# A change to a kernel

A Trainium2 kernel in Tile. Each change is traced through the code before it is run; then its result is given, and at the end why.

## The inputs

From the reference program:

~~~python
D_MODEL = 1024
BATCH = 1
SEQ = 1024
DEPTH = 1
DEC_BATCH = 1
DEC_SEQ = 1024
PAST_LEN = 128
D_ATTN = D_MODEL // 2
ATTN_HEAD_DIM = 64
ATTN_HEADS = D_ATTN // ATTN_HEAD_DIM
DILATED_BRANCHES = ((128, 1), (512, 4), (2048, 16))
REL_BUCKETS = 32
REL_MAX_DIST = 1024
D_SSD = D_MODEL - D_ATTN
SSD_HEAD_DIM = 64
SSD_HEADS = D_SSD // SSD_HEAD_DIM
SSD_GROUPS = 2
SSD_STATE = 128
SSD_CONV = 5
SSD_CHUNK = 128
D_FF = -(-8 * D_MODEL // (3 * 256)) * 256
D_IN_PROJ = 3 * D_ATTN + 2 * D_SSD + 2 * SSD_GROUPS * SSD_STATE + 2 * SSD_HEADS
DEEPNORM_ALPHA = (2 * DEPTH) ** 0.25
DEEPNORM_BETA = (8 * DEPTH) ** -0.25
NORM_EPS = 1e-5
kernel_name = 'hymba_ssd_dilated_encoder'
_first_inputs = setup_inputs
_narrow_inputs = setup_inputs
~~~

The reference program's inputs, by name, type and shape:

~~~text
x_prompt: float32 [1, 1024, 1024]
x_sample: float32 [1, 1024, 1024]
rel_bias: float32 [32, 8]
w_in: float32 [1, 1024, 3088]
conv_w: float32 [1, 5, 1024]
conv_b: float32 [1, 1024]
dt_bias_fwd: float32 [1, 8]
dt_bias_bwd: float32 [1, 8]
a_log_fwd: float32 [1, 8]
a_log_bwd: float32 [1, 8]
d_skip: float32 [1, 8]
attn_norm_g: float32 [1, 512]
ssd_norm_g: float32 [1, 512]
w_out: float32 [1, 1024, 1024]
ln1_g: float32 [1, 1024]
ln1_b: float32 [1, 1024]
w_gate: float32 [1, 1024, 2816]
w_up: float32 [1, 1024, 2816]
w_down: float32 [1, 2816, 1024]
ln2_g: float32 [1, 1024]
ln2_b: float32 [1, 1024]
~~~

## The kernel

This version passes the check below.

~~~python
import math
from contextlib import ExitStack, contextmanager
import numpy as np
import concourse.bass as bass
import concourse.tile as tile
from concourse import mybir
F32 = mybir.dt.float32
F32R = mybir.dt.float32r
I32 = mybir.dt.int32
AF = mybir.ActivationFunctionType
ALU = mybir.AluOpType
PSUM = bass.MemoryType.PSUM
DRAM = bass.MemoryType.DRAM
P = 128
S = 1024
D = 1024
H = 8
NT = S // P
NF = 2816 // P
ALPHA = 2 ** 0.25
EPS = 1e-5
BIG = 1e30
WT = 1088
def _bucket(rel):
    half, max_exact = 16, 8
    ret = (rel > 0).astype(np.int32) * half
    n = np.abs(rel)
    large = max_exact + (np.log(np.maximum(n, 1) / max_exact)
                         / math.log(1024 / max_exact) * (half - max_exact)).astype(np.int32)
    large = np.minimum(large, half - 1)
    return ret + np.where(n < max_exact, n, large)
def _constants():
    rel1 = np.arange(384) - 127 - 64
    d = np.arange(128) - 63
    rel2 = np.concatenate([4 * d + dl for dl in range(-3, 4)])
    rels = np.concatenate([rel1, 4 * rel2, 16 * d])
    onehot = (np.arange(32)[:, None] == _bucket(rels)[None, :]).astype(np.float32)
    out = np.concatenate([np.abs(rel1) > 64, np.abs(rel2) > 64])
    mask = np.broadcast_to(np.where(out, np.float32(BIG), np.float32(0)), (8, out.size)).copy()
    i = np.arange(P)
    sq = np.concatenate([i[:, None] == i[None, :], i[:, None] <= i[None, :],
                         i[:, None] >= i[None, :], np.ones((P, P), bool)], axis=1).astype(np.float32)
    return onehot, mask, sq
def _feature_chunks(w):
    k, n = w.shape
    return np.ascontiguousarray(w.reshape(k // P, P, n // P, P).transpose(2, 1, 0, 3))
def _column_units(w, cols):
    k, n = w.shape
    return np.ascontiguousarray(w.reshape(k // P, P, n // cols, cols).transpose(2, 1, 0, 3))
def _layout(inp):
    f = {}
    x = np.stack([np.asarray(inp["x_prompt"])[0], np.asarray(inp["x_sample"])[0]])
    f["xn"] = x.reshape(2, NT, P, D)
    f["xt"] = x.reshape(2, 2, 512, 8, P).transpose(0, 1, 4, 3, 2)
    w = np.asarray(inp["w_in"])[0]
    f["w_qk"] = _feature_chunks(w[:, 0:1024])
    f["w_xbc"] = _feature_chunks(w[:, 2048:3072])
    v1 = np.concatenate([w[:, 1280:1536], w[:, 3072:3088]], axis=1)
    f["w_v0"] = _column_units(w[:, 1024:1280], 256)
    f["w_v1"] = _column_units(v1, 272)
    f["w_z"] = _column_units(w[:, 1536:2048], 256)
    f["w_o"] = _column_units(np.asarray(inp["w_out"])[0], 256)
    f["w_g"] = _feature_chunks(np.asarray(inp["w_gate"])[0])
    f["w_u"] = _feature_chunks(np.asarray(inp["w_up"])[0])
    f["w_d"] = np.asarray(inp["w_down"])[0].reshape(NF, P, D)
    cw = np.concatenate([np.asarray(inp["conv_w"])[0], np.asarray(inp["conv_b"])], axis=0)
    f["convwb"] = cw.reshape(6, 8, P).transpose(2, 1, 0)
    f["dtp"] = np.concatenate([np.asarray(inp["dt_bias_fwd"])[0], np.asarray(inp["dt_bias_bwd"])[0],
                               np.asarray(inp["a_log_fwd"])[0], np.asarray(inp["a_log_bwd"])[0],
                               np.asarray(inp["d_skip"])[0]]).reshape(1, 40)
    f["g_att"] = np.asarray(inp["attn_norm_g"])[0].reshape(4, P).T
    f["g_ssd"] = np.asarray(inp["ssd_norm_g"])
    f["ln"] = np.stack([np.asarray(inp[n])[0] for n in ("ln1_g", "ln1_b", "ln2_g", "ln2_b")])
    f["relb"] = np.asarray(inp["rel_bias"])
    f["onehot"], f["bmask"], f["sq"] = _constants()
    return {n: np.ascontiguousarray(a) for n, a in f.items()}
class Layer:
    def __init__(self, tc, ins, outs, dbg):
        self.tc, self.nc, self.i, self.outs, self.dbg = tc, tc.nc, ins, outs, dbg
        self.n = 0
        self.streams = {}
    @contextmanager
    def stream(self, name, start):
        tc = self.tc
        old = tc.cur_priority
        tc.cur_priority = self.streams.get(name, start)
        yield
        self.streams[name] = tc.cur_priority
        tc.cur_priority = old
    def nm(self, s):
        self.n += 1
        return f"{s}_{self.n}"
    def bank(self, tag, shape=(P, 512)):
        return self.ps.tile(list(shape), F32, tag=tag, name=self.nm(tag))
    def t(self, pool, shape, tag, dtype=F32, bufs=None):
        kw = {} if bufs is None else {"bufs": bufs}
        return pool.tile(list(shape), dtype, tag=tag, name=self.nm(tag), **kw)
    def dump(self, name, ap, src):
        if self.dbg and name in self.dbg:
            self.nc.sync.dma_start(self.dbg[name] if ap is None else ap(self.dbg[name]), src)
    def split(self, hi, lo, raw, lo_engine):
        nc = self.nc
        nc.scalar.copy(hi, raw)
        lo_engine.tensor_tensor(lo, raw, hi.bitcast(F32), op=ALU.subtract)
    def weight(self, src, cols, eng=None):
        nc, n = self.nc, src.shape[1]
        raw = self.t(self.wp, [P, WT], "raw", bufs=3)
        hi = self.t(self.wp, [P, WT], "wsp", F32R)
        lo = self.t(self.wp, [P, WT], "wsp", F32R)
        v = lambda a: a[:, 0:n * cols].rearrange("p (a b) -> p a b", b=cols)
        nc.sync.dma_start(v(raw), src)
        self.split(hi[:, 0:n * cols], lo[:, 0:n * cols], raw[:, 0:n * cols], eng or nc.gpsimd)
        return v(hi), v(lo)
    def mm3(self, out, lhs, rhs, first, last):
        mm = self.nc.tensor.matmul
        mm(out, lhs[0], rhs[0], start=first, stop=False)
        mm(out, lhs[1], rhs[0], start=False, stop=False)
        mm(out, lhs[0], rhs[1], start=False, stop=last)
    def rsqrt(self, y, v, pool, n):
        ve = self.nc.vector
        s = self.t(pool, [P, n], "rs_i", I32, bufs=2)
        a = self.t(pool, [P, n], "rs_t", bufs=2)
        ve.tensor_scalar(s, v.bitcast(I32), 1, None, op0=ALU.logical_shift_right)
        ve.tensor_scalar(y.bitcast(I32), s, -1, 0x5F3759DF, op0=ALU.mult, op1=ALU.add)
        for _ in range(3):
            ve.tensor_tensor(a, y, y, op=ALU.mult)
            ve.scalar_tensor_tensor(a, a, -0.5, v, op0=ALU.mult, op1=ALU.mult)
            ve.scalar_tensor_tensor(y, a, 1.5, y, op0=ALU.add, op1=ALU.mult)
    def setup(self):
        nc, i, c = self.nc, self.i, self.cp
        sq = self.t(c, [P, 4 * P], "sq")
        nc.sync.dma_start(sq, i["sq"])
        self.ident, self.low, self.upp, self.ones = (sq[:, k * P:(k + 1) * P] for k in range(4))
        cw = self.t(c, [P, 8, 6], "convwb")
        nc.sync.dma_start(cw, i["convwb"])
        nc.vector.tensor_scalar(cw, cw, 0.5, None, op0=ALU.mult)
        self.cw = cw
        dtp = self.t(c, [P, 40], "dtp")
        nc.sync.dma_start(dtp, i["dtp"][0].partition_broadcast(P))
        self.dtp = dtp
        nc.scalar.activation(dtp[:, 16:32], dtp[:, 16:32], AF.Exp)
        ga = self.t(c, [P, 4], "gatt")
        nc.sync.dma_start(ga, i["g_att"])
        self.ga = ga
        gs = self.t(c, [P, 512], "gssd")
        nc.sync.dma_start(gs, i["g_ssd"][0].partition_broadcast(P))
        self.gs = gs
    def bias_tables(self):
        nc, i = self.nc, self.i
        self.tabD = self.dr.tile([P, H, 3, 256], F32, tag="tabD", name="tabD")
        d1 = self.dr.tile([H, P * 384], F32, tag="d1", name="d1")
        d2 = self.dr.tile([H, 7, 64 * P], F32, tag="d2", name="d2")
        with self.tc.tile_pool(name="tables", bufs=1) as p:
            rb = self.t(p, [32, H], "rb")
            nc.sync.dma_start(rb, i["relb"])
            oh = self.t(p, [32, 1408], "oh")
            nc.sync.dma_start(oh, i["onehot"])
            mk = self.t(p, [H, 1280], "mk")
            nc.sync.dma_start(mk, i["bmask"])
            tv = self.t(p, [H, 1408], "tv")
            for a in range(0, 1408, 512):
                b = min(a + 512, 1408)
                ps = self.bank("L")
                nc.tensor.matmul(ps[0:H, 0:b - a], rb, oh[:, a:b], start=True, stop=True)
                nc.vector.tensor_scalar(tv[:, a:b], ps[0:H, 0:b - a], -1.0, None, op0=ALU.mult)
            nc.vector.tensor_tensor(tv[:, 0:1280], tv[:, 0:1280], mk, op=ALU.add)
            n2 = tv[:, 384 + 3 * P:384 + 4 * P]
            n3 = tv[:, 1280:1408]
            mn = self.t(p, [H, P], "mn")
            e2 = self.t(p, [H, P], "e2")
            e3 = self.t(p, [H, P], "e3")
            nc.vector.tensor_tensor(mn, n2, n3, op=ALU.min)
            nc.vector.tensor_tensor(e2, mn, n2, op=ALU.subtract)
            nc.vector.tensor_tensor(e3, mn, n3, op=ALU.subtract)
            nc.scalar.activation(e2, e2, AF.Exp)
            nc.scalar.activation(e3, e3, AF.Exp)
            nc.vector.tensor_tensor(e2, e2, e3, op=ALU.add)
            nc.scalar.activation(e2, e2, AF.Ln)
            nc.vector.tensor_tensor(n2, mn, e2, op=ALU.subtract)
            nc.sync.dma_start(d1.rearrange("h (c k) -> h c k", k=384),
                              tv[:, 0:384].unsqueeze(1).broadcast_to([H, P, 384]))
            for k in range(7):
                nc.sync.dma_start(d2[:, k].rearrange("h (c k) -> h c k", k=P),
                                  tv[:, 384 + k * P:384 + (k + 1) * P].unsqueeze(1).broadcast_to([H, 64, P]))
        nc.sync.dma_start(self.tabD[:, :, 0, :],
                          d1[:, 127:127 + P * 383].rearrange("h (q r) -> q h r", r=383)[:, :, 0:256])
        for cp in range(2):
            for cq in range(2):
                for ck in range(4):
                    dl = ck - (2 * cp + cq) + 3
                    nc.sync.dma_start(
                        self.tabD[cq * 64:cq * 64 + 64, :, 1 + cp, ck * 64:ck * 64 + 64],
                        d2[:, dl, 63:63 + 64 * 127].rearrange("h (j r) -> j h r", r=127)[:, :, 0:64])
    def load_x(self, s):
        nc = self.nc
        self.x = []
        for h in range(2):
            hi = self.t(self.act, [P, 8, 512], "act", F32R)
            lo = self.t(self.act, [P, 8, 512], "act", F32R)
            for k in range(0, 8, 2):
                raw = self.t(self.wp, [P, WT], "raw", bufs=3)
                r = raw[:, 0:1024].rearrange("p (a b) -> p a b", b=512)
                nc.sync.dma_start(r, self.i["xt"][s, h, :, k:k + 2])
                self.split(hi[:, k:k + 2], lo[:, k:k + 2], r, nc.vector)
            self.x.append((hi, lo))
    def proj_feature(self, src, evac):
        w = self.weight(src, P)
        for h in range(2):
            ps = self.bank("mm")
            for k in range(8):
                self.mm3(ps, [a[:, k] for a in w], [a[:, k] for a in self.x[h]], k == 0, k == 7)
            evac(h, ps)
    def proj_token(self, src, cols, evac):
        w = [self.weight(src[:, 4 * a:4 * a + 4], cols) for a in range(2)]
        for T in range(NT):
            ps = self.bank("mm")[:, 0:cols]
            sl = slice((T % 4) * P, (T % 4) * P + P)
            for k in range(8):
                self.mm3(ps, [a[:, k, sl] for a in self.x[T // 4]],
                         [a[:, k % 4] for a in w[k // 4]], k == 0, k == 7)
            evac(T, ps)
    def proj_v(self, s, u):
        nc = self.nc
        def evac(T, ps):
            vs = self.t(self.sm, [P, 256], "vs", bufs=2)
            nc.scalar.copy(vs, ps[:, 0:256])
            nc.sync.dma_start(self.vD[T * P:(T + 1) * P, u * 256:u * 256 + 256], vs)
            if u == 1:
                nc.vector.tensor_tensor(self.dt[:, :, T, :], ps[:, 256:272].rearrange("p (d h) -> p d h", h=H),
                                        self.dtp[:, 0:16].rearrange("p (d h) -> p d h", h=H), op=ALU.add)
        src = self.i["w_v%d" % u][0]
        self.proj_token(src, 256 + 16 * u, evac)
    def conv_chunk(self, ci, p):
        nc = self.nc
        raw = self.t(p, [P, S + 4], "craw", bufs=2)
        nc.gpsimd.memset(raw[:, 0:2], 0.0)
        nc.gpsimd.memset(raw[:, S + 2:S + 4], 0.0)
        self.proj_feature(self.i["w_xbc"][ci],
                          lambda h, ps: nc.scalar.copy(raw[:, 2 + 512 * h:514 + 512 * h], ps))
        w = lambda k: self.cw[:, ci, k:k + 1]
        acc = self.t(p, [P, S], "cacc", bufs=2)
        nc.vector.tensor_scalar(acc, raw[:, 0:S], w(0), w(5), op0=ALU.mult, op1=ALU.add)
        for k in range(1, 5):
            nc.vector.scalar_tensor_tensor(acc, raw[:, k:k + S], w(k), acc, op0=ALU.mult, op1=ALU.add)
        th = self.t(p, [P, S], "cth", bufs=2)
        nc.scalar.activation(th, acc, AF.Tanh)
        dst = th if ci < 4 else self.bct[:, ci - 4]
        nc.vector.scalar_tensor_tensor(dst, th, 1.0, acc, op0=ALU.add, op1=ALU.mult)
        if ci < 6:
            for a in range(2):
                ps = self.bank("PT")
                for T in range(4):
                    nc.tensor.transpose(ps[:, T * P:(T + 1) * P],
                                        dst[:, (4 * a + T) * P:(4 * a + T + 1) * P], self.ident)
                out = self.xtok[:, 4 * a:4 * a + 4, ci * P:(ci + 1) * P] if ci < 4 else \
                    self.btok[:, 4 * a:4 * a + 4, (ci - 4) * P:(ci - 3) * P]
                nc.scalar.copy(out, ps.rearrange("p (a b) -> p a b", b=P))
    def ssd_scalars(self, p):
        nc, ve, ac = self.nc, self.nc.vector, self.nc.scalar
        fl = lambda a: a.rearrange("p d c h -> p (d c h)")
        sh = [P, 2, NT, H]
        mk = lambda n: self.t(p, sh, n)
        dt = self.dt
        e, z, w, r = mk("sp_e"), mk("sp_z"), mk("sp_w"), mk("sp_r")
        x = fl(dt)
        ac.activation(fl(e), x, AF.Abs)
        ac.activation(fl(e), fl(e), AF.Exp, scale=-1.0)
        ve.tensor_scalar(fl(r), fl(e), 2.0, None, op0=ALU.add)
        ve.reciprocal(fl(r), fl(r))
        ve.tensor_tensor(fl(z), fl(e), fl(r), op=ALU.mult)
        ve.tensor_tensor(fl(w), fl(z), fl(z), op=ALU.mult)
        ve.tensor_scalar(fl(r), fl(w), 2.0 / 19, None, op0=ALU.mult)
        for n in range(17, 1, -2):
            ve.scalar_tensor_tensor(fl(r), fl(r), 2.0 / n, fl(w), op0=ALU.add, op1=ALU.mult)
        ve.scalar_tensor_tensor(fl(r), fl(r), 2.0, fl(z), op0=ALU.add, op1=ALU.mult)
        ve.scalar_tensor_tensor(fl(dt), x, 0.0, fl(r), op0=ALU.max, op1=ALU.add)
        da, cum, ws, cd, ec = e, mk("cum"), mk("ws"), mk("cd"), mk("ec")
        for d in range(2):
            ve.tensor_tensor(da[:, d], dt[:, d],
                             self.dtp[:, 16 + 8 * d:24 + 8 * d].unsqueeze(1).broadcast_to([P, NT, H]), op=ALU.mult)
        ps = self.bank("L")
        nc.tensor.matmul(ps[:, 0:64], self.low, da[:, 0].rearrange("p c h -> p (c h)"), start=True, stop=True)
        nc.tensor.matmul(ps[:, 64:128], self.upp, da[:, 1].rearrange("p c h -> p (c h)"), start=True, stop=True)
        nc.tensor.matmul(ps[:, 128:256], self.ones, fl(da), start=True, stop=True)
        ve.tensor_copy(fl(cum), ps[:, 0:128])
        ac.activation(fl(cd), ps[:, 128:256], AF.Exp, scale=-1.0)
        ac.activation(fl(ec), fl(cum), AF.Exp, scale=-1.0)
        ve.tensor_tensor(fl(ws), ps[:, 128:256], fl(cum), op=ALU.subtract)
        ve.tensor_scalar(fl(ws), fl(ws), 0.0, None, op0=ALU.max)
        ac.activation(fl(ws), fl(ws), AF.Exp, scale=-1.0)
        ve.tensor_tensor(fl(ws), fl(ws), fl(dt), op=ALU.mult)
        pt = self.bank("PT")
        nc.tensor.transpose(pt[:, 0:P], fl(cum), self.ident)
        ct = self.t(p, [P, P], "ct")
        ve.tensor_copy(ct, pt[:, 0:P])
        cumD = self.dr.tile([2, NT, H, P], F32, tag="cumD", name=self.nm("cumD"))
        nc.sync.dma_start(cumD.rearrange("d c h q -> (d c h) q"), ct)
        self.cum, self.ws, self.cd, self.ec, self.cumD = cum, ws, cd, ec, cumD
        nf = mk("nf")
        ve.tensor_scalar(fl(nf), fl(cum), -1.0, None, op0=ALU.mult)
        self.ncum = nf
    def hb(self, a):
        return a.unsqueeze(2).broadcast_to([P, H, 64])
    def ssd_state(self, d, c, p):
        nc = self.nc
        xw = self.t(p, [P, 512], "t2k")
        nc.gpsimd.tensor_tensor(xw.rearrange("p (h e) -> p h e", e=64),
                                self.xtok[:, c].rearrange("p (h e) -> p h e", e=64),
                                self.hb(self.ws[:, d, c]), op=ALU.mult)
        ps = self.bank("PT")
        for g in range(2):
            nc.tensor.matmul(ps[:, g * 256:g * 256 + 256], self.btok[:, c, g * P:(g + 1) * P],
                             xw[:, g * 256:g * 256 + 256], start=True, stop=True)
        return ps
    def ssd(self, p):
        nc, ve = self.nc, self.nc.vector
        h64 = lambda a: a.rearrange("p (h e) -> p h e", e=64)
        prevb = self.t(self.act, [P, NT, 512], "act")
        for c in range(NT - 1, 0, -1):
            ps = self.ssd_state(1, c, p)
            if c == NT - 1:
                ve.tensor_copy(prevb[:, c - 1], ps)
            else:
                tm = self.t(p, [P, 512], "t2k")
                nc.gpsimd.tensor_tensor(h64(tm), h64(prevb[:, c]), self.hb(self.cd[:, 1, c]), op=ALU.mult)
                ve.tensor_tensor(prevb[:, c - 1], ps, tm, op=ALU.add)
        sf = None
        for c in range(NT):
            tok = slice(c * P, (c + 1) * P)
            yd = self.bank("PV")
            for g in range(2):
                ar = self.t(p, [P, 2, 4, P], "arow", bufs=2)
                for d in range(2):
                    nc.sync.dma_start(ar[:, d], self.cumD[d, c, 4 * g:4 * g + 4, :].partition_broadcast(P))
                cb = self.bank("L")[:, 0:P]
                nc.tensor.matmul(cb, self.bct[:, g, tok], self.bct[:, 2 + g, tok], start=True, stop=True)
                cbm = self.t(p, [P, 2, P], "cbm", bufs=2)
                ve.tensor_tensor(cbm[:, 0], cb, self.low, op=ALU.mult)
                ve.tensor_tensor(cbm[:, 1], cb, self.upp, op=ALU.mult)
                e = self.t(p, [P, 4, P], "t2k")
                w = self.t(p, [P, 4, P], "t2k")
                for j in range(4):
                    h = 4 * g + j
                    nc.scalar.activation(e[:, j], ar[:, 0, j], AF.Relu, bias=self.ncum[:, 0, c, h:h + 1])
                    ve.scalar_tensor_tensor(e[:, j], ar[:, 1, j], self.ncum[:, 1, c, h:h + 1], e[:, j],
                                            op0=ALU.add, op1=ALU.max)
                    nc.scalar.mul(w[:, j], cbm[:, 0], self.dt[:, 0, c, h:h + 1])
                    ve.scalar_tensor_tensor(w[:, j], cbm[:, 1], self.dt[:, 1, c, h:h + 1], w[:, j],
                                            op0=ALU.mult, op1=ALU.add)
                nc.scalar.activation(e, e, AF.Exp, scale=-1.0)
                ve.tensor_tensor(w, w, e, op=ALU.mult)
                for j in range(4):
                    h = 4 * g + j
                    nc.tensor.matmul(yd[:, h * 64:h * 64 + 64], w[:, j], self.xtok[:, c, h * 64:h * 64 + 64],
                                     start=True, stop=True)
            u = self.t(p, [P, 512], "t2k")
            nc.gpsimd.tensor_tensor(h64(u), h64(self.xtok[:, c]), self.hb(self.dtp[:, 32:40]), op=ALU.mult)
            if c < NT - 1:
                pst = self.ssd_state(0, c, p)
            for d, st in ((0, sf), (1, prevb[:, c] if c < NT - 1 else None)):
                if st is None:
                    continue
                yo = self.bank("L")
                for g in range(2):
                    nc.tensor.matmul(yo[:, g * 256:g * 256 + 256], self.bct[:, 2 + g, tok],
                                     st[:, g * 256:g * 256 + 256], start=True, stop=True)
                tm = self.t(p, [P, 512], "t2k")
                ve.tensor_tensor(h64(tm), h64(yo), self.hb(self.ec[:, d, c]), op=ALU.mult)
                nc.gpsimd.tensor_tensor(u, u, tm, op=ALU.add)
            ve.tensor_tensor(self.xtok[:, c], yd, u, op=ALU.add)
            if c < NT - 1:
                sn = self.t(p, [P, 512], "sf", bufs=2)
                if sf is None:
                    ve.tensor_copy(sn, pst)
                else:
                    tm = self.t(p, [P, 512], "t2k")
                    nc.gpsimd.tensor_tensor(h64(tm), h64(sf), self.hb(self.cd[:, 0, c]), op=ALU.mult)
                    ve.tensor_tensor(sn, pst, tm, op=ALU.add)
                sf = sn
    def gate_y(self, p):
        nc, ve = self.nc, self.nc.vector
        for u in range(2):
            def evac(T, ps):
                th = self.t(p, [P, 256], "zth", bufs=2)
                y = self.xtok[:, T, u * 256:u * 256 + 256]
                nc.scalar.activation(th, ps, AF.Tanh, scale=0.5)
                ve.scalar_tensor_tensor(th, th, 1.0, ps, op0=ALU.add, op1=ALU.mult)
                ve.scalar_tensor_tensor(y, th, 0.5, y, op0=ALU.mult, op1=ALU.mult)
                if u == 1:
                    sq = self.t(self.wp, [P, WT], "wsp")[:, 0:512]
                    nc.scalar.activation(sq, self.xtok[:, T], AF.Square, accum_out=self.ss[:, 8 + T:9 + T])
            self.proj_token(self.i["w_z"][u], 256, evac)
        self.rms_scale(8)
    def rms_scale(self, a):
        v = self.t(self.sm, [P, 8], "ssv", bufs=2)
        self.nc.vector.tensor_scalar(v, self.ss[:, a:a + 8], 1.0 / 512, EPS, op0=ALU.mult, op1=ALU.add)
        self.rsqrt(self.rr[:, a:a + 8], v, self.sm, 8)
    def mix_y(self):
        nc = self.nc
        hi = self.t(self.act, [P, 4, S], "act", F32R)
        lo = self.t(self.act, [P, 4, S], "act", F32R)
        for T in range(NT):
            y = self.xtok[:, T]
            nc.gpsimd.tensor_tensor(y, y, self.gs, op=ALU.mult)
            self.to_features(hi, lo, y, T)
        return hi, lo
    def mix_a(self):
        nc, ve = self.nc, self.nc.vector
        hi = self.t(self.act, [P, 4, S], "act", F32R)
        lo = self.t(self.act, [P, 4, S], "act", F32R)
        for h in range(2):
            sl = slice(h * 512, h * 512 + 512)
            for c in range(4):
                src = self.oT[:, c, sl]
                nc.scalar.mul(hi[:, c, sl], src, self.ga[:, c:c + 1])
                ve.scalar_tensor_tensor(lo[:, c, sl], src, self.ga[:, c:c + 1], hi[:, c, sl].bitcast(F32),
                                        op0=ALU.mult, op1=ALU.subtract)
        self.rms_scale(0)
        return hi, lo
    def proj_qk(self, c):
        nc = self.nc
        for k in range(2):
            nat = self.t(self.wp, [P, WT], "wsp")[:, 0:S]
            sc = -0.125 if k == 0 else 1.0
            self.proj_feature(self.i["w_qk"][4 * k + c],
                              lambda h, ps: nc.scalar.mul(nat[:, h * 512:h * 512 + 512], ps, sc))
            nc.sync.dma_start(self.qkD[k, c], nat)
    def qk_pair(self, c, p):
        nc = self.nc
        out = []
        for k in range(2):
            nat = self.t(p, [P, S], "qkn", bufs=2)
            nc.sync.dma_start(nat, self.qkD[k, c])
            per = self.t(p, [P, S], "qkp", bufs=2)
            for u in range(4):
                nc.gpsimd.tensor_copy(per[:, u * 256:u * 256 + 256].rearrange("p (c j) -> p c j", j=64),
                                      nat.rearrange("p (j c u) -> p u c j", c=4, u=4)[:, u])
            out += [nat, per]
        return out
    def attention_pair(self, c, p, vt):
        nc, ve = self.nc, self.nc.vector
        qn, qp, kn, kp = self.qk_pair(c, p)
        tab = self.t(p, [P, 2, 3, 256], "tab", bufs=1)
        nc.sync.dma_start(tab, self.tabD[:, 2 * c:2 * c + 2])
        st = self.t(p, [P, 2, 2, 2, NT], "st", bufs=2)
        o = self.oT[:, c]
        o23 = self.t(p, [P, S], "o23", bufs=1)
        for br in range(2):
            for T0 in range(0, NT, 2):
                if T0 % 4 == 0:
                    pv = self.bank("PV")
                win = []
                for T in (T0, T0 + 1):
                    if br == 0:
                        lo, hi = max(0, T * P - 64), min(S, T * P + 192)
                        win.append((lo, hi, lo - (T * P - 64), 0, ((T - 1) % 8, T)))
                    else:
                        u = T // 2
                        win.append((u * 256, u * 256 + 256, 0, 1 + T % 2, (8 + 2 * u, 9 + 2 * u)))
                q, kk = (qn, kn) if br == 0 else (qp, kp)
                PTs = []
                lgs = [self.bank("L") for _ in range(2)]
                for t, (lo, hi, ko, ti, sl) in enumerate(win):
                    for h in range(2):
                        hp = slice(h * 64, h * 64 + 64)
                        T, n, x = T0 + t, hi - lo, t * 256 + ko
                        nc.tensor.matmul(lgs[h][:, x:x + n], q[hp, T * P:(T + 1) * P], kk[hp, lo:hi],
                                         start=True, stop=True)
                for h in range(2):
                    lg = lgs[h]
                    pr = self.t(p, [P, 512], "prob", bufs=3)
                    for t, (lo, hi, ko, ti, sl) in enumerate(win):
                        T, n, x = T0 + t, hi - lo, t * 256 + ko
                        w = pr[:, x:x + n]
                        m = st[:, br, 0, h, T:T + 1]
                        ve.tensor_tensor_reduce(w, lg[:, x:x + n], tab[:, h, ti, ko:ko + n], 1.0, 3e38,
                                                ALU.add, ALU.min, accum_out=m)
                        nc.scalar.activation(w, w, AF.Exp, bias=m, scale=-1.0, accum_out=st[:, br, 1, h, T:T + 1])
                        if n < 256:
                            z = t * 256 if ko else t * 256 + n
                            nc.gpsimd.memset(pr[:, z:z + 64], 0.0)
                    pt = self.bank("PT")
                    for j in range(4):
                        nc.tensor.transpose(pt[:, j * P:(j + 1) * P], pr[:, j * P:(j + 1) * P], self.ident)
                    PT = self.t(p, [P, 512], "pt", bufs=2)
                    if h == 0:
                        nc.scalar.copy(PT, pt)
                    else:
                        ve.tensor_copy(PT, pt)
                    PTs.append(PT)
                for t in range(2):
                    for ch in range(2):
                        for h in range(2):
                            x = (c % 2) * P + h * 64
                            nc.tensor.matmul(pv[h * 64:h * 64 + 64, ((T0 + t) % 4) * P:((T0 + t) % 4) * P + P],
                                             vt[:, win[t][4][ch], x:x + 64],
                                             PTs[h][:, (2 * t + ch) * P:(2 * t + ch + 1) * P],
                                             start=(ch == 0), stop=(ch == 1))
                if T0 % 4 == 2:
                    if br == 0:
                        nc.scalar.copy(o[:, (T0 - 2) * P:(T0 + 2) * P], pv)
                    else:
                        ov = o23.rearrange("p (j c u) -> p u c j", c=4, u=4)
                        for u2 in range(2):
                            ve.tensor_copy(ov[:, T0 // 2 - 1 + u2],
                                           pv[:, u2 * 256:u2 * 256 + 256].rearrange("p (c j) -> p c j", j=64))
        ps = self.bank("PT")
        nc.tensor.transpose(ps[0:64, 0:P], st.rearrange("p a b h t -> p (a b h t)"), self.ident)
        stT = self.t(p, [64, P], "stT", bufs=1)
        ve.tensor_copy(stT, ps[0:64, 0:P])
        sD = self.dr.tile([2, 2, 2, S], F32, tag="sD", name=self.nm("sD"), bufs=2)
        nc.sync.dma_start(sD.rearrange("a b h (t q) -> (a b h t) q", q=P), stT)
        m4 = self.t(p, [32, 4, 64], "m4", bufs=1)
        for k in range(2):
            nc.sync.dma_start(m4[:, k], sD[0, k].rearrange("h (s r) -> (h s) r", r=64))
            for h in range(2):
                src = sD[1, k, h].rearrange("(w s j) -> s w j", w=16, j=4)
                nc.sync.dma_start(m4[h * 16:h * 16 + 16, 2 + k].rearrange("s (w j) -> s w j", j=4), src)
        pm = lambda a: a.rearrange("s (u c j) -> s j c u", u=4, c=4)
        nt = lambda a: a.rearrange("s (j c u) -> s j c u", c=4, u=4)
        w4 = self.t(p, [32, 4, 64], "w4", bufs=1)
        m23, d23, e1, e2 = (w4[:, k] for k in range(4))
        for b in range(4):
            ve.tensor_copy(nt(m23)[:, b], pm(m4[:, 2])[:, b])
            ve.tensor_copy(nt(d23)[:, b], pm(m4[:, 3])[:, b])
        ve.tensor_tensor(e1, m4[:, 0], m23, op=ALU.min)
        ve.tensor_tensor(e2, e1, m23, op=ALU.subtract)
        ve.tensor_tensor(e1, e1, m4[:, 0], op=ALU.subtract)
        nc.scalar.activation(w4[:, 2:4], w4[:, 2:4], AF.Exp)
        ve.tensor_tensor(m23, e1, m4[:, 1], op=ALU.mult)
        ve.tensor_tensor(d23, e2, d23, op=ALU.mult)
        ve.tensor_tensor(m23, m23, d23, op=ALU.add)
        ve.reciprocal(m23, m23)
        ve.tensor_tensor(e1, e1, m23, op=ALU.mult)
        ve.tensor_tensor(e2, e2, m23, op=ALU.mult)
        wD = self.dr.tile([2, 2, S], F32, tag="wD", name=self.nm("wD"), bufs=2)
        nc.sync.dma_start(wD.rearrange("b h (s r) -> (h s) b r", r=64), w4[:, 2:4])
        wb = []
        for b in range(2):
            w = self.t(self.wp, [P, WT], "wsp")[:, 0:S]
            for h in range(2):
                nc.sync.dma_start(w[h * 64:h * 64 + 64], wD[b, h].partition_broadcast(64))
            wb.append(w)
        ve.tensor_tensor(o, o, wb[0], op=ALU.mult)
        nc.gpsimd.tensor_tensor(o23, o23, wb[1], op=ALU.mult)
        nc.gpsimd.tensor_tensor(o, o, o23, op=ALU.add)
        sq = wb[0]
        nc.scalar.activation(sq, o, AF.Square)
        pq = self.bank("L")
        for T in range(NT):
            nc.tensor.matmul(pq[:, T:T + 1], sq[:, T * P:(T + 1) * P], self.ones[:, 0:1], start=True, stop=True)
        if c == 0:
            ve.tensor_copy(self.ss[:, 0:8], pq[:, 0:8])
        else:
            ve.tensor_tensor(self.ss[:, 0:8], self.ss[:, 0:8], pq[:, 0:8], op=ALU.add)
    def load_v(self, hf):
        nc = self.nc
        vt = self.t(self.act, [P, 16, 256], "act")
        v = self.vD[:, hf * 256:hf * 256 + 256]
        nc.sync.dma_start(vt[:, 0:7], v[64:960].rearrange("(t p) n -> p t n", p=P))
        nc.sync.dma_start(vt[0:64, 7], v[960:1024])
        nc.sync.dma_start(vt[64:128, 7], v[0:64])
        pm = v.rearrange("(j c e u) n -> e j u c n", c=2, e=2, u=4)
        for e in range(2):
            for u in range(4):
                nc.sync.dma_start(vt[e * 64:e * 64 + 64, 8 + 2 * u:10 + 2 * u], pm[e, :, u])
        return vt
    def to_features(self, hi, lo, src, T):
        nc = self.nc
        ps = self.bank("PT")
        for k in range(4):
            nc.tensor.transpose(ps[:, k * P:(k + 1) * P], src[:, k * P:(k + 1) * P], self.ident)
        v = ps.rearrange("p (a b) -> p a b", b=P)
        sl = slice(T * P, (T + 1) * P)
        nc.scalar.copy(hi[:, :, sl], v)
        nc.vector.tensor_tensor(lo[:, :, sl], v, hi[:, :, sl].bitcast(F32), op=ALU.subtract)
    def layer_norm(self, y, p):
        ve = self.nc.vector
        bs = self.t(p, [P, 2, 6], "bs", bufs=2)
        mv = self.t(p, [P, 2], "mv", bufs=2)
        rs = self.t(p, [P, 1], "rs", bufs=2)
        for k in range(2):
            ve.bn_stats(bs[:, k], y[:, k * 512:k * 512 + 512])
        ve.bn_aggr(mv, bs.rearrange("p a b -> p (a b)"))
        ve.tensor_scalar(mv[:, 1:2], mv[:, 1:2], EPS, None, op0=ALU.add)
        self.rsqrt(rs, mv[:, 1:2], p, 1)
        ve.scalar_tensor_tensor(mv[:, 0:1], mv[:, 0:1], -1.0, rs, op0=ALU.mult, op1=ALU.mult)
        self.nc.scalar.activation(y, y, AF.Identity, bias=mv[:, 0:1], scale=rs)
    def ln_params(self, pool, k, tag):
        out = []
        for j in range(2):
            t = self.t(pool, [P, WT], tag)[:, 0:D]
            self.nc.sync.dma_start(t, self.i["ln"][2 * k + j].partition_broadcast(P))
            out.append(t)
        return out
    def out_half(self, a, mix, tiles, eng):
        nc, ve = self.nc, self.nc.vector
        for n in range(4):
            w = self.weight(self.i["w_o"][n][:, 4 * a:4 * a + 4], 256, eng[n % 2])
            for T in tiles:
                ps = self.bank("mm")[:, 0:256]
                for k in range(4):
                    self.mm3(ps, [m[:, k, T * P:(T + 1) * P] for m in mix], [m[:, k] for m in w], k == 0, k == 3)
                y = self.acc[T // 4][:, T % 4, n * 256:n * 256 + 256]
                ve.scalar_tensor_tensor(y, ps, self.rr[:, 8 * a + T:8 * a + T + 1], y, op0=ALU.mult, op1=ALU.add)
    def residual(self, s):
        nc = self.nc
        self.acc = []
        for h in range(2):
            acc = self.t(self.act, [P, 4, D], "act")
            self.acc.append(acc)
            for T in range(4):
                nc.sync.dma_start(acc[:, T], self.i["xn"][s, 4 * h + T])
                nc.scalar.mul(acc[:, T], acc[:, T], ALPHA)
    def out_proj(self, mix, p):
        nc, ve = self.nc, self.nc.vector
        g, b = self.ln_params(p, 0, "ln1")
        self.x = []
        for h in range(2):
            self.out_half(0, mix, range(4 * h, 4 * h + 4), (ve, nc.gpsimd))
            hi = self.t(self.act, [P, 8, 512], "act", F32R)
            lo = self.t(self.act, [P, 8, 512], "act", F32R)
            self.x.append((hi, lo))
            for T in range(4):
                y = self.acc[h][:, T]
                self.layer_norm(y, p)
                nc.gpsimd.tensor_tensor(y, y, g, op=ALU.mult)
                nc.gpsimd.tensor_tensor(y, y, b, op=ALU.add)
                for k in range(2):
                    self.to_features(hi[:, 4 * k:4 * k + 4], lo[:, 4 * k:4 * k + 4], y[:, k * 512:k * 512 + 512], T)
    def ffn(self, s, p):
        nc, ve = self.nc, self.nc.vector
        for f0 in list(range(0, NF - 4, 2)) + [NF - 4]:
            G = 4 if f0 == NF - 4 else 2
            hid = []
            for f in range(f0, f0 + G):
                wg = self.weight(self.i["w_g"][f], P)
                wu = self.weight(self.i["w_u"][f], P)
                hi = self.t(p, [P, S], "hid", F32R, bufs=8)
                lo = self.t(p, [P, S], "hid", F32R, bufs=8)
                hid.append((hi, lo))
                for h in range(2):
                    pg, pu = self.bank("mm"), self.bank("L")
                    for k in range(8):
                        self.mm3(pg, [a[:, k] for a in wg], [a[:, k] for a in self.x[h]], k == 0, k == 7)
                    for k in range(8):
                        self.mm3(pu, [a[:, k] for a in wu], [a[:, k] for a in self.x[h]], k == 0, k == 7)
                    t = self.t(p, [P, 512], "ht", bufs=3)
                    sl = slice(h * 512, h * 512 + 512)
                    nc.scalar.activation(t, pg, AF.Tanh, scale=0.5)
                    ve.scalar_tensor_tensor(t, t, 1.0, pg, op0=ALU.add, op1=ALU.mult)
                    ve.scalar_tensor_tensor(t, t, 0.5, pu, op0=ALU.mult, op1=ALU.mult)
                    self.split(hi[:, sl], lo[:, sl], t, nc.gpsimd)
            wd = [self.weight(self.i["w_d"][f].unsqueeze(1), D) for f in range(f0, f0 + G)]
            last = f0 + G >= NF
            if last:
                g2, b2 = self.ln_params(self.wp, 1, "wsp")
            for T in range(NT):
                y = self.acc[T // 4][:, T % 4]
                for n in range(2):
                    ps = self.bank("PT" if n == 0 else "PV")
                    for j in range(G):
                        self.mm3(ps, [a[:, T * P:(T + 1) * P] for a in hid[j]],
                                 [a[:, 0, n * 512:n * 512 + 512] for a in wd[j]], j == 0, j == G - 1)
                    yn = y[:, n * 512:n * 512 + 512]
                    if f0 == 0:
                        ve.scalar_tensor_tensor(yn, yn, ALPHA, ps, op0=ALU.mult, op1=ALU.add)
                    else:
                        ve.tensor_tensor(yn, ps, yn, op=ALU.add)
                if last:
                    self.layer_norm(y, p)
                    nc.gpsimd.tensor_tensor(y, y, g2, op=ALU.mult)
                    nc.gpsimd.tensor_tensor(y, y, b2, op=ALU.add)
                    nc.sync.dma_start(self.outs[s][T * P:(T + 1) * P], y)
    def sequence(self, s):
        tc, base = self.tc, (s + 1) * 1000000
        fill = lambda: self.stream(f"fill{s}", base + 200000)
        attend = lambda: self.stream(f"att{s}", base + 100000)
        close = lambda: self.stream(f"close{s}", base + 300000)
        tc.cur_priority = base
        self.vD = self.dr.tile([S, 512], F32, tag="vD", name=self.nm("vD"), bufs=2)
        self.qkD = self.dr.tile([2, 4, P, S], F32, tag="qkD", name=self.nm("qkD"), bufs=2)
        self.ss = self.t(self.sm, [P, 16], "ss", bufs=2)
        self.rr = self.t(self.sm, [P, 16], "rr", bufs=2)
        self.load_x(s)
        self.xtok = self.t(self.act, [P, NT, 512], "act")
        self.bct = self.t(self.act, [P, 4, S], "act")
        with tc.tile_pool(name=f"mid{s}", bufs=1) as mid:
            self.dt = self.t(mid, [P, 2, NT, H], "dt")
            self.btok = self.t(mid, [P, NT, 256], "btok")
            self.proj_v(s, 1)
            with tc.tile_pool(name=f"conv{s}", bufs=2) as p:
                for ci in range(8):
                    self.conv_chunk(ci, p)
            if s == 0:
                self.bias_tables()
            with fill():
                self.proj_v(s, 0)
                for c in range(4):
                    self.proj_qk(c)
            with tc.tile_pool(name=f"ssd{s}", bufs=6) as p:
                self.ssd_scalars(mid)
                self.ssd(p)
        self.dump("y", lambda a: a[s].rearrange("(t p) n -> p t n", p=P), self.xtok)
        with tc.tile_pool(name=f"att{s}", bufs=4) as p:
            with fill():
                self.gate_y(p)
                self.dump("yg", lambda a: a[s].rearrange("(t p) n -> p t n", p=P), self.xtok)
            with attend():
                self.oT = self.t(self.act, [P, 4, S], "act")
                for c in range(4):
                    if c % 2 == 0:
                        vt = self.load_v(c // 2)
                    self.attention_pair(c, p, vt)
                    if c == 2:
                        with fill():
                            mix = self.mix_y()
                            self.residual(s)
                            self.out_half(1, mix, range(NT), (self.nc.gpsimd, self.nc.gpsimd))
                self.dump("oT", lambda a: a[s].rearrange("(t p) n -> p t n", p=P), self.oT)
                mix = self.mix_a()
        with close():
            with tc.tile_pool(name=f"out{s}", bufs=2) as p:
                self.out_proj(mix, p)
                for h in range(2):
                    self.dump("x1", lambda a: a[s, h * 512:h * 512 + 512].rearrange("(t p) n -> p t n", p=P),
                              self.acc[h])
            with tc.tile_pool(name=f"ffn{s}", bufs=2) as p:
                self.ffn(s, p)
    def run(self):
        tc = self.tc
        with ExitStack() as st:
            pool = lambda n, b, **k: st.enter_context(tc.tile_pool(name=n, bufs=b, **k))
            self.cp = pool("const", 1)
            self.sm = pool("small", 1)
            self.act = pool("act", 7)
            self.wp = pool("weights", 8)
            self.dr = pool("dram", 1, space=DRAM)
            self.ps = st.enter_context(tc.tile_pool(name="psum", bufs=2, space=PSUM))
            _bank = self.bank
            bufs = {"mm": 3, "L": 2, "PT": 2, "PV": 1}
            self.bank = lambda tag, shape=(P, 512): self.ps.tile(list(shape), F32, tag=tag, name=self.nm(tag),
                                                                 bufs=bufs[tag])
            self.setup()
            for s in range(2):
                self.sequence(s)
def _build(nc, arrays, dbg=None):
    ins = {n: nc.dram_tensor("in_" + n, a.shape, F32, kind="ExternalInput").ap() for n, a in arrays.items()}
    outs = [nc.dram_tensor(f"out_{s}", (S, D), F32, kind="ExternalOutput").ap() for s in range(2)]
    dbg = {n: nc.dram_tensor("dbg_" + n, sh, F32, kind="ExternalOutput").ap() for n, sh in (dbg or {}).items()}
    with tile.TileContext(nc) as tc:
        Layer(tc, ins, outs, dbg).run()
def kernel(**inputs):
    import concourse.bacc as bacc
    from concourse.bass_utils import run_bass_kernel_spmd
    nc = bacc.Bacc("TRN2", target_bir_lowering=False, num_devices=1)
    arrays = _layout(inputs)
    _build(nc, arrays)
    r = run_bass_kernel_spmd(nc, [{"in_" + n: a for n, a in arrays.items()}], core_ids=[0])
    return tuple(r.results[0][f"out_{s}"].reshape(1, S, D) for s in range(2))
~~~

## The check

Each version is built for the chip and then run in the instruction-level simulator with its race detector on. The run must end, and the outputs must be finite and agree with the reference within bounds. A version can fail by a data race, a semaphore race, a deadlock, NaN or inf, wrong values, a read of memory that it has not written, or a refusal by the build. The simulator fills memory that was never written with NaN and refuses most reads of bytes that still belong to an earlier tile. Tile gives a tile its slot at its first write; tiles of one tag take their slots in the order in which the code first writes them, while other ready work may be reordered; a deadlock over slots is found when the kernel is built.

## Change 1, to the kernel above

~~~diff
--- before.py
+++ after.py
@@ -20,7 +20,7 @@
 ALPHA = 2 ** 0.25
 EPS = 1e-5
 BIG = 1e30
-WT = 1088
+WT = 1024
 def _bucket(rel):
     half, max_exact = 16, 8
     ret = (rel > 0).astype(np.int32) * half
@@ -142,9 +142,6 @@
         ga = self.t(c, [P, 4], "gatt")
         nc.sync.dma_start(ga, i["g_att"])
         self.ga = ga
-        gs = self.t(c, [P, 512], "gssd")
-        nc.sync.dma_start(gs, i["g_ssd"][0].partition_broadcast(P))
-        self.gs = gs
     def bias_tables(self):
         nc, i = self.nc, self.i
         self.tabD = self.dr.tile([P, H, 3, 256], F32, tag="tabD", name="tabD")
@@ -211,25 +208,29 @@
                 self.mm3(ps, [a[:, k] for a in w], [a[:, k] for a in self.x[h]], k == 0, k == 7)
             evac(h, ps)
     def proj_token(self, src, cols, evac):
-        w = [self.weight(src[:, 4 * a:4 * a + 4], cols) for a in range(2)]
+        g = WT // cols
+        w = [self.weight(src[:, a:min(a + g, 8)], cols) for a in range(0, 8, g)]
         for T in range(NT):
             ps = self.bank("mm")[:, 0:cols]
             sl = slice((T % 4) * P, (T % 4) * P + P)
             for k in range(8):
                 self.mm3(ps, [a[:, k, sl] for a in self.x[T // 4]],
-                         [a[:, k % 4] for a in w[k // 4]], k == 0, k == 7)
+                         [a[:, k % g] for a in w[k // g]], k == 0, k == 7)
             evac(T, ps)
     def proj_v(self, s, u):
         nc = self.nc
+        stage = []
         def evac(T, ps):
-            vs = self.t(self.sm, [P, 256], "vs", bufs=2)
-            nc.scalar.copy(vs, ps[:, 0:256])
-            nc.sync.dma_start(self.vD[T * P:(T + 1) * P, u * 256:u * 256 + 256], vs)
+            if T % 4 == 0:
+                stage.append(self.t(self.sm, [P, WT], "stg", bufs=2).rearrange("p (t n) -> p t n", n=256))
+            nc.scalar.copy(stage[-1][:, T % 4], ps[:, 0:256])
+            if T % 4 == 3:
+                nc.sync.dma_start(self.vD[(T - 3) * P:(T + 1) * P, u * 256:u * 256 + 256]
+                                  .rearrange("(t p) n -> p t n", p=P), stage[-1])
             if u == 1:
                 nc.vector.tensor_tensor(self.dt[:, :, T, :], ps[:, 256:272].rearrange("p (d h) -> p d h", h=H),
                                         self.dtp[:, 0:16].rearrange("p (d h) -> p d h", h=H), op=ALU.add)
-        src = self.i["w_v%d" % u][0]
-        self.proj_token(src, 256 + 16 * u, evac)
+        self.proj_token(self.i["w_v%d" % u][0], 256 + 16 * u, evac)
     def conv_chunk(self, ci, p):
         nc = self.nc
         raw = self.t(p, [P, S + 4], "craw", bufs=2)
@@ -381,13 +382,13 @@
         nc, ve = self.nc, self.nc.vector
         for u in range(2):
             def evac(T, ps):
-                th = self.t(p, [P, 256], "zth", bufs=2)
+                th = self.t(self.sm, [P, WT], "stg", bufs=2)[:, 0:256]
                 y = self.xtok[:, T, u * 256:u * 256 + 256]
                 nc.scalar.activation(th, ps, AF.Tanh, scale=0.5)
                 ve.scalar_tensor_tensor(th, th, 1.0, ps, op0=ALU.add, op1=ALU.mult)
                 ve.scalar_tensor_tensor(y, th, 0.5, y, op0=ALU.mult, op1=ALU.mult)
                 if u == 1:
-                    sq = self.t(self.wp, [P, WT], "wsp")[:, 0:512]
+                    sq = self.t(self.sm, [P, WT], "stg", bufs=2)[:, 0:512]
                     nc.scalar.activation(sq, self.xtok[:, T], AF.Square, accum_out=self.ss[:, 8 + T:9 + T])
             self.proj_token(self.i["w_z"][u], 256, evac)
         self.rms_scale(8)
@@ -399,10 +400,12 @@
         nc = self.nc
         hi = self.t(self.act, [P, 4, S], "act", F32R)
         lo = self.t(self.act, [P, 4, S], "act", F32R)
+        gs = self.t(self.sm, [P, WT], "stg", bufs=2)[:, 0:512]
+        nc.sync.dma_start(gs, self.i["g_ssd"][0].partition_broadcast(P))
         for T in range(NT):
             y = self.xtok[:, T]
-            nc.gpsimd.tensor_tensor(y, y, self.gs, op=ALU.mult)
-            self.to_features(hi, lo, y, T)
+            nc.gpsimd.tensor_tensor(y, y, gs, op=ALU.mult)
+            self.to_features(hi, lo, y, T, "mm")
         return hi, lo
     def mix_a(self):
         nc, ve = self.nc, self.nc.vector
@@ -420,7 +423,7 @@
     def proj_qk(self, c):
         nc = self.nc
         for k in range(2):
-            nat = self.t(self.wp, [P, WT], "wsp")[:, 0:S]
+            nat = self.t(self.sm, [P, WT], "stg", bufs=2)
             sc = -0.125 if k == 0 else 1.0
             self.proj_feature(self.i["w_qk"][4 * k + c],
                               lambda h, ps: nc.scalar.mul(nat[:, h * 512:h * 512 + 512], ps, sc))
@@ -491,7 +494,7 @@
                 for t in range(2):
                     for ch in range(2):
                         for h in range(2):
-                            x = (c % 2) * P + h * 64
+                            x = h * 64
                             nc.tensor.matmul(pv[h * 64:h * 64 + 64, ((T0 + t) % 4) * P:((T0 + t) % 4) * P + P],
                                              vt[:, win[t][4][ch], x:x + 64],
                                              PTs[h][:, (2 * t + ch) * P:(2 * t + ch + 1) * P],
@@ -535,16 +538,14 @@
         ve.tensor_tensor(e2, e2, m23, op=ALU.mult)
         wD = self.dr.tile([2, 2, S], F32, tag="wD", name=self.nm("wD"), bufs=2)
         nc.sync.dma_start(wD.rearrange("b h (s r) -> (h s) b r", r=64), w4[:, 2:4])
-        wb = []
-        for b in range(2):
-            w = self.t(self.wp, [P, WT], "wsp")[:, 0:S]
+        for b, eng in ((1, nc.gpsimd), (0, ve)):
+            w = self.t(p, [P, S], "wb", bufs=1)
             for h in range(2):
                 nc.sync.dma_start(w[h * 64:h * 64 + 64], wD[b, h].partition_broadcast(64))
-            wb.append(w)
-        ve.tensor_tensor(o, o, wb[0], op=ALU.mult)
-        nc.gpsimd.tensor_tensor(o23, o23, wb[1], op=ALU.mult)
+            y = o23 if b else o
+            eng.tensor_tensor(y, y, w, op=ALU.mult)
         nc.gpsimd.tensor_tensor(o, o, o23, op=ALU.add)
-        sq = wb[0]
+        sq = o23
         nc.scalar.activation(sq, o, AF.Square)
         pq = self.bank("L")
         for T in range(NT):
@@ -553,10 +554,10 @@
             ve.tensor_copy(self.ss[:, 0:8], pq[:, 0:8])
         else:
             ve.tensor_tensor(self.ss[:, 0:8], self.ss[:, 0:8], pq[:, 0:8], op=ALU.add)
-    def load_v(self, hf):
-        nc = self.nc
-        vt = self.t(self.act, [P, 16, 256], "act")
-        v = self.vD[:, hf * 256:hf * 256 + 256]
+    def load_v(self, c):
+        nc = self.nc
+        vt = self.vt[:, c % 2]
+        v = self.vD[:, c * P:(c + 1) * P]
         nc.sync.dma_start(vt[:, 0:7], v[64:960].rearrange("(t p) n -> p t n", p=P))
         nc.sync.dma_start(vt[0:64, 7], v[960:1024])
         nc.sync.dma_start(vt[64:128, 7], v[0:64])
@@ -565,9 +566,9 @@
             for u in range(4):
                 nc.sync.dma_start(vt[e * 64:e * 64 + 64, 8 + 2 * u:10 + 2 * u], pm[e, :, u])
         return vt
-    def to_features(self, hi, lo, src, T):
-        nc = self.nc
-        ps = self.bank("PT")
+    def to_features(self, hi, lo, src, T, tag="PT"):
+        nc = self.nc
+        ps = self.bank(tag)
         for k in range(4):
             nc.tensor.transpose(ps[:, k * P:(k + 1) * P], src[:, k * P:(k + 1) * P], self.ident)
         v = ps.rearrange("p (a b) -> p a b", b=P)
@@ -617,7 +618,7 @@
         g, b = self.ln_params(p, 0, "ln1")
         self.x = []
         for h in range(2):
-            self.out_half(0, mix, range(4 * h, 4 * h + 4), (ve, nc.gpsimd))
+            self.out_half(0, mix, range(4 * h, 4 * h + 4), (ve, ve))
             hi = self.t(self.act, [P, 8, 512], "act", F32R)
             lo = self.t(self.act, [P, 8, 512], "act", F32R)
             self.x.append((hi, lo))
@@ -630,8 +631,8 @@
                     self.to_features(hi[:, 4 * k:4 * k + 4], lo[:, 4 * k:4 * k + 4], y[:, k * 512:k * 512 + 512], T)
     def ffn(self, s, p):
         nc, ve = self.nc, self.nc.vector
-        for f0 in list(range(0, NF - 4, 2)) + [NF - 4]:
-            G = 4 if f0 == NF - 4 else 2
+        for f0 in list(range(0, NF - 6, 2)) + [NF - 6, NF - 3]:
+            G = 3 if f0 >= NF - 6 else 2
             hid = []
             for f in range(f0, f0 + G):
                 wg = self.weight(self.i["w_g"][f], P)
@@ -654,7 +655,8 @@
             wd = [self.weight(self.i["w_d"][f].unsqueeze(1), D) for f in range(f0, f0 + G)]
             last = f0 + G >= NF
             if last:
-                g2, b2 = self.ln_params(self.wp, 1, "wsp")
+                gb = self.t(self.act, [P, 2, D], "act")
+                nc.sync.dma_start(gb, self.i["ln"][2:4].partition_broadcast(P))
             for T in range(NT):
                 y = self.acc[T // 4][:, T % 4]
                 for n in range(2):
@@ -669,8 +671,8 @@
                         ve.tensor_tensor(yn, ps, yn, op=ALU.add)
                 if last:
                     self.layer_norm(y, p)
-                    nc.gpsimd.tensor_tensor(y, y, g2, op=ALU.mult)
-                    nc.gpsimd.tensor_tensor(y, y, b2, op=ALU.add)
+                    (ve if T % 2 else nc.gpsimd).tensor_tensor(y, y, gb[:, 0], op=ALU.mult)
+                    nc.gpsimd.tensor_tensor(y, y, gb[:, 1], op=ALU.add)
                     nc.sync.dma_start(self.outs[s][T * P:(T + 1) * P], y)
     def sequence(self, s):
         tc, base = self.tc, (s + 1) * 1000000
@@ -683,6 +685,8 @@
         self.ss = self.t(self.sm, [P, 16], "ss", bufs=2)
         self.rr = self.t(self.sm, [P, 16], "rr", bufs=2)
         self.load_x(s)
+        if s == 0:
+            self.setup()
         self.xtok = self.t(self.act, [P, NT, 512], "act")
         self.bct = self.t(self.act, [P, 4, S], "act")
         with tc.tile_pool(name=f"mid{s}", bufs=1) as mid:
@@ -708,11 +712,10 @@
                 self.dump("yg", lambda a: a[s].rearrange("(t p) n -> p t n", p=P), self.xtok)
             with attend():
                 self.oT = self.t(self.act, [P, 4, S], "act")
+                self.vt = self.t(self.act, [P, 2, 16, P], "act")
                 for c in range(4):
-                    if c % 2 == 0:
-                        vt = self.load_v(c // 2)
-                    self.attention_pair(c, p, vt)
-                    if c == 2:
+                    self.attention_pair(c, p, self.load_v(c))
+                    if c == 0:
                         with fill():
                             mix = self.mix_y()
                             self.residual(s)
@@ -734,14 +737,13 @@
             self.cp = pool("const", 1)
             self.sm = pool("small", 1)
             self.act = pool("act", 7)
-            self.wp = pool("weights", 8)
+            self.wp = pool("weights", 7)
             self.dr = pool("dram", 1, space=DRAM)
             self.ps = st.enter_context(tc.tile_pool(name="psum", bufs=2, space=PSUM))
             _bank = self.bank
-            bufs = {"mm": 3, "L": 2, "PT": 2, "PV": 1}
+            bufs = {"mm": 2, "L": 2, "PT": 2, "PV": 2}
             self.bank = lambda tag, shape=(P, 512): self.ps.tile(list(shape), F32, tag=tag, name=self.nm(tag),
                                                                  bufs=bufs[tag])
-            self.setup()
             for s in range(2):
                 self.sequence(s)
 def _build(nc, arrays, dbg=None):
~~~

### Trace

1. Inventory, in diff order.
   - `WT` goes from 1088 to 1024. This resizes tags `raw`, `wsp` and `ln1`.
   - `setup` loses the `gssd` tile and `self.gs`.
   - `proj_token` splits weights by `g = WT // cols`.
   - `proj_v` stages four token tiles in `stg` (pool `sm`, 2 slots) and issues one DMA per four.
   - `gate_y` takes `th` and `sq` from `stg`.
   - `mix_y` loads `gs` into `stg` and transposes through bank tag `mm`.
   - `proj_qk` takes `nat` from `stg`.
   - `attention_pair` uses `x = h * 64`, one-slot tag `wb`, and `sq = o23`.
   - `load_v` takes `c` and fills half `c % 2` of `self.vt`.
   - `out_half` for mix 0 splits on vector only.
   - `ffn` has new groups, a `gb` tile from `act`, and alternates the engine of the gain multiply.
   - `sequence` calls `setup` after `load_x`, allocates `vt` once, and moves the fill from `c == 2` to `c == 0`.
   - `wsp` drops from 8 slots to 7. PSUM becomes mm 2, L 2, PT 2, PV 2.

2. Does every use of a `WT` tile fit in 1024? In `weight`, `n * cols` is 8*128 = 1024 for feature chunks, 4*256 = 1024 for `w_z`, `w_v0` and `w_o`, and 1*1024 for `w_d`. For `w_v1`, `g = 1024 // 272 = 3`, so the slices are 0:3, 3:6 and 6:8, with widths 816, 816 and 544. `load_x` uses `raw[:, 0:1024]`. All fit.

3. `proj_token` indices: with g = 3, k = 0 reads w[0][0], k = 4 reads w[1][1], and k = 7 reads w[2][1], the second of two blocks. With g = 4, k = 7 reads w[1][3]. Each k meets its own rows. Output width 272 fp32 is inside one bank.

4. Can three split weights lock tag `wsp`? They hold 6 tiles out of 7. The seventh serves the next weight's `hi`, and its `lo` waits until the T loop releases a slot. The T loop needs only tiles earlier in tag order, so it can finish.

5. `proj_v` trips: T = 0 appends a tile viewed [P,4,256], T = 0..3 write `stage[-1][:, 0..3]`, and T = 3 stores vD rows 0:512. T = 4 appends the second tile, and T = 7 stores rows 512:1024. The source view `p t n` matches `.rearrange("(t p) n -> p t n", p=P)`. All four quarters are written before each store. Columns `u * 256` are as before. The dt evacuation still runs for each T.

6. Tag `stg` in code order for one sequence: `proj_v(1)` 2, `proj_v(0)` 2, `proj_qk` 8, `gate_y` 8 and then 16 (th, sq alternating), and `gs` 1. Could a holder wait for a later tile? A `proj_v` tile waits on `mm` banks of its own projection. `nat` is fully written by h = 0 and 1, then stored. `sq` is released after one Square. `gs` is held for eight gpsimd multiplies and is followed only by the next sequence. No holder needs a successor, so this closes.

7. Who writes `gs` before it is read? `nc.sync.dma_start(gs, ...)` precedes the loop and fills all 512 columns read. `self.gs` has no reader left.

8. `setup` now follows `load_x(0)`. `load_x` reads only `i["xt"]` and `raw`. The first use of `dtp` is in `proj_v(s, 1)`, and `cw` and `ident` are first used in `conv_chunk`. Both come after the call, and for s = 1 the attributes persist.

9. Tag `act`, 7 slots.
   - Load and SSD: x 4, xtok, bct, prevb = 7.
   - First writes after ssd are vt (in `load_v(0)`) and then oT (at T0 = 2). They use bct and prevb, free once ssd ends. Live: x 4, xtok, vt, oT = 7.
   - The fill at c == 0 first writes mix hi and lo, then acc 2. These need the four x slots, released after `gate_y`. Live: xtok, vt, oT, hi, lo, acc 2 = 7.
   - Does `gate_y` need anything from the fill? It needs `mm`, `wsp` and `stg`, all earlier in tag order. Attention needs L, PT and PV. No cycle.
   - `mix_a` hi and lo follow the release of xtok, vt or the first mix.
   - `out_proj` h = 0: acc 2 + mix 2 + x 2 = 6. At h = 1 the two new x tiles are written after `out_half` reads the mix for the last time. With oT gone one slot is free, and the second comes from the mix.
   - `gb`: acc 2 + x 4 + gb = 7. It fits exactly, ahead of the next `load_x`.

10. `mix_y` on `mm`: a transposed bank can wait for `hi`'s slot. That slot comes from x, whose last readers are `gate_y` matmuls on earlier `mm` tiles, and from oT's earlier first write, which uses no `mm`. `out_half` follows. Closed. PSUM total is 2+2+2+2 = 8 banks, the eight 2 KiB banks that the Trainium skill's PSUM page gives.

11. `vt`: `self.vt[:, c % 2]` is [P,16,128]. The old column was hf*256 + (c%2)*128 + h*64 = c*128 + h*64; the new one is `v = self.vD[:, c * P:(c + 1) * P]` plus `h * 64`, the same. Slots 0:7, 7 (two halves) and 8..15 are all written. `load_v(2)` overwrites half 0 after pair 0's matmuls read it. Both go through one tile, so Tile records that write-after-read. Pair 0 never reads half 1 while it is unwritten.

12. `wb`, one slot: b = 1 is loaded in both partition halves, gpsimd scales o23, and the tile ends. Then b = 0 takes the slot and vector scales `o`. e1 sits at `w4[:, 2]` (b = 0, for o) and e2 at `w4[:, 3]` (b = 1, for o23), so the pairing is right. `sq = o23` is overwritten by Square only after gpsimd's add reads it, which is a dependency on the same tile. The pq matmuls read it next, and the following pair's o23 waits for release.

13. The fill at c == 0 reads `rr[:, 8 + T]`, written by `rms_scale(8)` in `gate_y`. Attention writes `ss[:, 0:8]` only, and `rms_scale(0)` comes after c = 3. The local `mix` is later rebound to `mix_a()`, while the fill's use is already traced. No mix-up.

14. `ffn` groups: NF = 22, so f0 = 0, 2, ..., 14 (G 2), then 16 and 19 (G 3). They cover 0..21 once. `last` is 19+3 >= 22. `wd` holds 6 of 7 `wsp` tiles and `hid` 6 of 8. When a group of 3 follows, its third pair waits for the earlier group's down projection, which depends only on earlier tiles. `gb` no longer competes for `wsp`.

15. `gb` contents: `i["ln"][2:4]` is ln2_g then ln2_b; broadcast gives [P,2,D]. `gb[:, 0]` multiplies and `gb[:, 1]` adds. Vector and gpsimd operands are SBUF fp32 starting at partition 0, and no PSUM operand reaches gpsimd.

16. Space per partition against the passing code: raw -768, wsp 8*4352 to 7*4096 = -6144, gssd -2048, vs -2048, stg +8192. The sum is -2816. The attention pool adds wb 4096 and drops zth 2048, for a net of -768. The other phases shrink, so the build has room.

17. Weighing: no step left a fault. The riskiest access is the fill's four `act` tiles placed at c == 0 with 7 slots, plus `gb` as an exact seventh. It closes by the counts of step 9; `self.vt = self.t(self.act, [P, 2, 16, P], "act")` also removes a later second `vt` tile from the order. The remaining doubt is a scheduling effect not visible in these lines. The forecast is a pass.

Verdict before the run: it passes the check (chance of passing: 91 in 100).

### Result

The version passed the check.

## Why change 1 passed

A near version deadlocked:

~~~text
DeadlockException: Deadlock detected!
Tile wsp_1469_10149 (needed by I-10152, InstTensorTensor from kernel.py::104) is waiting for a slot of tag 'wsp' of pool 'weights' (bufs=7); all of that tag's slots are held by wsp_1459_10130, wsp_1460_10131, wsp_1462_10136, wsp_1463_10137, wsp_1465_10142, wsp_1466_10143, wsp_1468_10148.
Tile PT_1485_10261 (needed by I-10262, InstMatmult from kernel.py::116) is waiting for a slot of tag 'PT' of pool 'psum' (bufs=2); all of that tag's slots are held by PT_1471_10155, PT_1478_10208.
[cut]
~~~

From that version to this one:

~~~diff
--- before.py
+++ after.py
@@ -632,6 +632,6 @@
     def ffn(self, s, p):
         nc, ve = self.nc, self.nc.vector
-        for f0 in list(range(0, NF - 4, 2)) + [NF - 4]:
-            G = 4 if f0 == NF - 4 else 2
+        for f0 in list(range(0, NF - 6, 2)) + [NF - 6, NF - 3]:
+            G = 3 if f0 >= NF - 6 else 2
             hid = []
             for f in range(f0, f0 + G):
@@ -672,5 +672,5 @@
                 if last:
                     self.layer_norm(y, p)
-                    ve.tensor_tensor(y, y, gb[:, 0], op=ALU.mult)
+                    (ve if T % 2 else nc.gpsimd).tensor_tensor(y, y, gb[:, 0], op=ALU.mult)
                     nc.gpsimd.tensor_tensor(y, y, gb[:, 1], op=ALU.add)
                     nc.sync.dma_start(self.outs[s][T * P:(T + 1) * P], y)
~~~

The place closest to breaking is the down projection of the last `ffn` groups. `wd = [self.weight(...) ...]` keeps a hi and a lo `wsp` tile for every block of the group. Each output bank sums over all `G` blocks, and the tiles are read until T = 7. So 2G slots must exist together, and change 1 leaves 7 (`pool("weights", 7)`).

`G = 3 if f0 >= NF - 6 else 2` needs 6. The near version's final group had G = 4 and needed 8.

Its message fits: seven tiles hold the tag, and `wsp_1469`, the missing eighth, is needed by an `InstTensorTensor`, the `lo` subtraction in `split`. Counting names (raw, hi, lo per weight) gives 1459/1460, 1462/1463, 1465/1466, 1468/1469: four weights. 1470 is then `gb`, and `PT_1471`, `PT_1478` and `PT_1485` are the banks of T = 0, 1, 2. None can finish without the fourth lo, so no `wsp` slot is released.

The kernel before the change also used G = 4, but `pool("weights", 8)` protected it: 8 tiles in 8 slots. The deciding rule, that the build stops when a tile waits for a slot of a full tag and no holder can be released without that tile, comes from the message and the task's statement of the check. The alternated gain-multiply engine is unlikely to matter, since it adds no `wsp` tile; it was not run alone.

On a chip. No chip run of this version is shown, and a pass in the simulator leaves that open.

The trace in hindsight. Step 14 decided it: `wd` holds 6 of 7 `wsp` tiles, the count that separates this version from the near one. It did not test four blocks against 7 slots, and step 17 ranked the `act` tiles as riskiest instead.

One detail in step 14 is false: "When a group of 3 follows, its third pair waits". That holds for f0 = 16, where 4 of 8 `hid` slots are held. At f0 = 19 the earlier group holds 6, so the second pair already waits. The wait still ends, because the earlier down projection uses only earlier tiles.

The other counts, including 816/816/544 and -2816, recount correctly. The pass settles step 17's scheduling doubt for this build; no left-out line carried a step.

To carry over. When a pool loses a slot, find each list of split weights kept alive across an accumulation and check that twice its length fits the new count, the last, larger group included.
